# A change to a kernel

A Trainium2 kernel in Tile for eight cores. Each change is traced through the code before it is run; then its result is given, and at the end why.

## The inputs

From the reference program:

~~~python
D_MODEL = 1024
BATCH = 1
SEQ = 512
DEPTH = 1
GRID_W = 64
D_A = D_MODEL
A_BLOCKS = 16
A_BW = D_A // A_BLOCKS
CONV_W = 4
RG_C = 8.0
N_HEADS = 16
HEAD_DIM = 64
D_B = N_HEADS * HEAD_DIM
WIN_R = 8
WIN_C = 16
IN_SPLITS = (D_A, D_A, D_B, D_B, D_B, D_B, D_MODEL, D_MODEL)
IN_COLS = sum(IN_SPLITS)
EPS = 1e-6
kernel_name = "hybrid_rglru_natten_gated_encoder"
_drawn_inputs = setup_float32
def setup_float32(seed: int = 0) -> dict:
    key = jax.random.key(0)
    ks = jax.random.split(key, 26)
    n = lambda k, shp, s: jax.random.normal(k, shp, jnp.float32) * s
    def lam_init(k):
        a0 = jax.random.uniform(k, (DEPTH, D_A), jnp.float32, 0.9, 0.999)
        u = a0 ** (1.0 / RG_C)
        return jnp.log(u) - jnp.log1p(-u)
    return {
        "x": n(ks[0], (BATCH, SEQ, D_MODEL), 1.0),
        "c": n(ks[1], (BATCH, D_MODEL), 1.0),
        "g_pre": 1.0 + n(ks[2], (DEPTH, D_MODEL), 0.02),
        "w_c": n(ks[3], (DEPTH, D_MODEL, 3 * D_MODEL), D_MODEL ** -0.5),
        "b_c": n(ks[4], (DEPTH, 3 * D_MODEL), 0.02),
        "w_in": n(ks[5], (DEPTH, D_MODEL, IN_COLS), D_MODEL ** -0.5),
        "conv_w": n(ks[6], (DEPTH, CONV_W, D_A), CONV_W ** -0.5),
        "conv_b": n(ks[7], (DEPTH, D_A), 0.02),
        "w_r_f": n(ks[8], (DEPTH, A_BLOCKS, A_BW, A_BW), A_BW ** -0.5),
        "b_r_f": n(ks[9], (DEPTH, D_A), 0.02),
        "w_i_f": n(ks[10], (DEPTH, A_BLOCKS, A_BW, A_BW), A_BW ** -0.5),
        "b_i_f": n(ks[11], (DEPTH, D_A), 0.02),
        "lam_f": lam_init(ks[12]),
        "w_r_b": n(ks[13], (DEPTH, A_BLOCKS, A_BW, A_BW), A_BW ** -0.5),
        "b_r_b": n(ks[14], (DEPTH, D_A), 0.02),
        "w_i_b": n(ks[15], (DEPTH, A_BLOCKS, A_BW, A_BW), A_BW ** -0.5),
        "b_i_b": n(ks[16], (DEPTH, D_A), 0.02),
        "lam_b": lam_init(ks[17]),
        "rpb": n(ks[18], (DEPTH, N_HEADS, 2 * WIN_R - 1, 2 * WIN_C - 1), 0.1),
        "w_pa": n(ks[19], (DEPTH, D_A, D_MODEL), D_A ** -0.5),
        "w_pb": n(ks[20], (DEPTH, D_B, D_MODEL), D_B ** -0.5),
        "w_o": n(ks[21], (DEPTH, D_MODEL, D_MODEL), D_MODEL ** -0.5),
        "g_final": 1.0 + n(ks[22], (D_MODEL,), 0.02),
    }
def setup_float32(seed=0):
    import zlib
    import numpy as np
    out = dict(_drawn_inputs(seed))
    spreads = {}
    factors = {'g_pre': 3.217,
     'b_r_f': 41.145,
     'b_i_f': 30.907,
     'b_r_b': 44.594,
     'b_i_b': 30.159,
     'rpb': 8.0,
     'g_final': 7.741}
    for name, (base, spread) in spreads.items():
        noise = np.random.default_rng([zlib.crc32(name.encode()), seed]).standard_normal(out[name].shape)
        drawn = base * np.exp(spread * noise) if base else spread * noise
        out[name] = __import__('jax').numpy.asarray(drawn.astype(out[name].dtype))
    for name, factor in factors.items():
        out[name] = (out[name] * factor).astype(out[name].dtype)
    return out
def setup_inputs():
    return {k: jnp.asarray(v).astype(jnp.bfloat16) for k, v in setup_float32(0).items()}
~~~

## The kernel

This version passes the check below. Lines that stand in the diff are not repeated here, as marked.

~~~python
import numpy as np
import concourse.bass as bass
from concourse import mybir
BF = mybir.dt.bfloat16
F32 = mybir.dt.float32
ACT = mybir.ActivationFunctionType
ALU = mybir.AluOpType
AX = mybir.AxisListType
GROUPS = [list(range(8))]
NEG = -1e30
def input_shard_spec():
    c8 = ("core_a", "core_b", "hbm")
    return {
        "x": (None, c8, None),
        "w_c": (None, None, c8),
        "b_c": (None, c8),
        "conv_w": (None, None, c8),
        "conv_b": (None, c8),
        "w_r_f": (None, c8, None, None),
        "b_r_f": (None, c8),
        "w_i_f": (None, c8, None, None),
        "b_i_f": (None, c8),
        "lam_f": (None, c8),
        "w_r_b": (None, c8, None, None),
        "b_r_b": (None, c8),
        "w_i_b": (None, c8, None, None),
        "b_i_b": (None, c8),
        "lam_b": (None, c8),
        "rpb": (None, c8, None, None),
    }
def _mask_table():
    m = np.full((128, 3, 32), NEG, np.float32)
    for p in range(128):
        cl = 8 * (p // 64) + 7 - p % 8
        for t, lo in enumerate((max(cl, 8), cl, min(cl, 8))):
            m[p, t, lo : lo + 16] = 0.0
    return m.reshape(128, 96)
def kernel(tc, ins, outs):
    nc = tc.nc
    out = outs[0]
    from contextlib import ExitStack
    with ExitStack() as es:
        P = es.enter_context(tc.sbuf_pool(name="sb", bufs=1))
        ps = es.enter_context(tc.psum_pool(name="ps", bufs=3))
# ... lines 45 to 50 stand in the diff
            return ps.tile(list(shape), F32, name=name, tag="acc")
        xs = T([64, 1024], BF, "xs")
# ... lines 53 to 62 stand in the diff
            out=ident[:], in_=ident[:], pattern=[[-1, 128]], compare_op=ALU.is_equal, fill=0.0,
            base=0, channel_multiplier=1,
        )
        one = T([128, 1], F32, "one")
# ... lines 67 to 81 stand in the diff
        w = {s: T([128, 8, 128], BF, f"w_{s}") for s in SEC}
        def load_w(s):
# ... lines 84 to 105 stand in the diff
        nc.scalar.activation(junk[:, 0:640], xs[:, 0:640], ACT.Square, accum_out=ssa[:])
        nc.vector.scalar_tensor_tensor(junk[:, 640:1024], xs[:, 640:1024], 1.0 / 1024, xs[:, 640:1024], ALU.mult,
                                       ALU.mult, accum_out=ssb[:])
# ... lines 109 to 190 stand in the diff
        nc.vector.tensor_tensor(l_m[:], l_m[:], l_n[:], ALU.add)
        for i, f in enumerate((4.0, -4.0, -8.0)):
# ... lines 193 to 199 stand in the diff
        def bias(pr, col, t, w0, n):
            tv = tb[:, 0, 0:1]
            src = bass.AP(tv.tensor, tv.offset + w0, [list(tv.ap[0]), [256, 2], [31, 8], [1, n]])
            nc.vector.tensor_tensor(
                out=bm[:, :, pr, col : col + 8 * n].rearrange("p h (r w) -> p h r w", w=n),
                in0=src,
# ... lines 206 to 229 stand in the diff
            return ap.rearrange("p (r g c) -> p r g c", g=8, c=8)
        def tok(ap, c0, n):
            return ap.rearrange("p (r c) -> p r c", c=64)[:, :, c0 : c0 + n]
        def proj(name, wt_):
            b = bank(f"p_{name}")
            for k in range(8):
                nc.tensor.matmul(b[:], wt_[:, k, :], ht[k][:], start=(k == 0), stop=(k == 7))
            return b
        xap = T([128, 515], BF, "xap")
        nc.gpsimd.memset(xap[:, 0:2], 0.0)
        nc.gpsimd.memset(xap[:, 514:515], 0.0)
        b = proj("xa", w["xa"])
        nc.scalar.activation(xap[:, 2:514], b[:], ACT.Identity)
# ... lines 243 to 262 stand in the diff
        nc.scalar.activation(vT[:, 0:3, :].rearrange("p t (r c) -> p r t c", c=16),
                             tok(b[:], 8, 48).rearrange("p r (t c) -> p r t c", c=16), ACT.Identity)
        nc.vector.tensor_copy(vT[:, 3, :].rearrange("p (g r c) -> p r g c", g=2, c=8), nat(b[:])[:, :, 0:8:7, :])
        VT = ((3, 0), (0, 1), (1, 2), (2, 3))
        ot = ps_o.tile([128, 512], F32, name="ot")
        mx = T([128, 2, 4], F32, "mx")
        rs = T([128, 2, 4], F32, "rs")
        rr = T([128, 2, 4], F32, "rr")
        pe = T([128, 2, 4, 256], BF, "pe")
        pn = T([128, 2, 4, 256], BF, "pn")
        ptT = T([128, 2, 4, 2, 128], BF, "ptT")
        def scores(pr):
            S = []
            for h in range(2):
                S.append(ps_s.tile([128, 2, 256], F32, name="S", tag="S"))
                nc.tensor.matmul(S[h][:].rearrange("p a b -> p (a b)"), ident[:], bm[:, h, pr, :], start=True, stop=True,
                                 skip_group_check=True)
            for i in range(2):
                blk = 2 * pr + i
                if blk == 0:
                    segs = ((0, 0, 8), (128, 8, 16))
                elif blk == 3:
                    segs = ((0, 40, 16), (192, 56, 8))
                else:
                    segs = ((0, 16 * blk - 8, 16), (128, 16 * blk + 8, 16))
                for col, c0, n in segs:
                    for h in range(2):
# ... lines 290 to 318 stand in the diff
                    for h in range(2):
# ... lines 320 to 326 stand in the diff
        z = T([128, 2, 512], F32, "z")
# ... lines 328 to 395 stand in the diff
        for j in range(4):
            for half in range(2):
                nc.tensor.matmul(pg[64 * half : 64 * half + 64, j * 128 : (j + 1) * 128],
                                 gcol[:, 4 * half + j : 4 * half + j + 1].to_broadcast([128, 64]), ident[:],
# ... lines 400 to 412 stand in the diff
        nc.gpsimd.tensor_copy(pair[0:64, 64:128], ident[0:64, 0:64])
        nc.gpsimd.tensor_copy(pair[64:128, 0:64], ident[64:128, 64:128])
        nc.gpsimd.tensor_copy(pair[64:128, 64:128], ident[64:128, 64:128])
        mT = T([128, 8, 64], BF, "mT")
        t1 = T([128, 8, 64], F32, "t1")
        t2 = T([128, 8, 64], F32, "t2")
        for src, wn, tt in ((ybr, "w_pb", t2), (yar, "w_pa", t1)):
            for hf in range(2):
                pp = bank("pp", (128, 4, 64))
                for mm in range(4):
                    for k in range(8):
                        c0 = (4 * hf + mm) * 128
                        nc.tensor.matmul(pp[:, mm, :], wp[wn][:, k, c0 : c0 + 128], src[:, k, :],
                                         start=(k == 0), stop=(k == 7))
                ms = slice(4 * hf, 4 * hf + 4)
                r0 = (4 if tt is t2 else 0) + 2 * hf
                nc.vector.tensor_tensor(tt[:, ms, :], pp[:], sgr[:, r0 : r0 + 2, :, :].rearrange("p r j f -> p (r j) f"),
                                        ALU.mult)
                if tt is t1:
                    nc.vector.tensor_tensor(mT[:, ms, :], t1[:, ms, :], t2[:, ms, :], ALU.add)
        pO = bank("pO")
        for k in range(8):
            for half in range(2):
                nc.tensor.matmul(pO[64 * half : 64 * half + 64, :], mT[:, k, :], wp["w_o"][:, k, 512 * half : 512 * half + 512],
                                 start=(k == 0), stop=(k == 7))
        y1 = T([128, 512], F32, "y1")
        nc.vector.tensor_tensor(y1[:], pO[:], gate[:], ALU.mult)
        y2 = T([128, 512], F32, "y2")
        nc.vector.tensor_tensor(y2[:], y1[:], xr[:], ALU.add)
        ssf = T([128, 1], F32, "ssf")
        junk2 = T([128, 512], F32, "junk2")
        nc.scalar.activation(junk2[:], y2[:], ACT.Square, accum_out=ssf[:])
        pss = bank("pss")
        nc.tensor.matmul(pss[:, 0:1], pair[:], ssf[:], start=True, stop=True)
        sf = T([128, 1], F32, "sf")
        nc.scalar.activation(sf[:], pss[:, 0:1], ACT.Sqrt, scale=1.0 / 1024, bias=eps[:])
        rf = T([128, 1], F32, "rf")
# ... lines 450 to 459 stand in the diff
            (nc.sync, nc.scalar)[half].dma_start(out=out[0, :, c].rearrange("(r t) j -> t r j", t=64), in_=fa[s, :, :])
~~~

## The check

Each version is built for the chip and then run in the instruction-level simulator with its race detector on. The run must end, and the outputs must be finite and agree with the reference within bounds. A version can fail by a data race, a semaphore race, a deadlock, NaN or inf, wrong values, a read of memory that it has not written, or a refusal by the build. The simulator fills memory that was never written with NaN and refuses most reads of bytes that still belong to an earlier tile. Tile gives a tile its slot at its first write; tiles of one tag take their slots in the order in which the code first writes them, while other ready work may be reordered; a deadlock over slots is found when the kernel is built.

## Change 1, to the kernel above

~~~diff
--- before.py
+++ after.py
@@ -45,6 +45,7 @@
         ps_s = es.enter_context(tc.psum_pool(name="ps_s", bufs=2))
         ps_t = es.enter_context(tc.psum_pool(name="ps_t", bufs=2))
         ps_o = es.enter_context(tc.psum_pool(name="ps_o", bufs=1))
+        es.enter_context(tc.manual_schedule())
         def T(shape, dt=F32, name=None):
             return P.tile(shape, dt, name=name)
         def bank(name, shape=(128, 512)):
@@ -53,10 +54,10 @@
         nc.sync.dma_start(out=xs[:], in_=ins["x"][0])
         prm = T([32, 128], BF, "prm")
         nc.scalar.dma_start(out=prm[0:8, :], in_=ins["c"][0].rearrange("(k p) -> k p", p=128))
+        nc.gpsimd.dma_start(out=prm[8:9, :], in_=ins["lam_f"][:, :])
+        nc.gpsimd.dma_start(out=prm[9:10, :], in_=ins["lam_b"][:, :])
         wc = T([128, 8, 384], BF, "wc")
         nc.sync.dma_start(out=wc[:], in_=ins["w_c"][0].rearrange("(k p) n -> p k n", p=128))
-        nc.scalar.dma_start(out=prm[8:16, :], in_=ins["g_pre"][0].rearrange("(k p) -> k p", p=128))
-        nc.scalar.dma_start(out=prm[16:19, :], in_=ins["b_c"][0].rearrange("(k p) -> k p", p=128))
         ident = T([128, 128], BF, "ident")
         nc.gpsimd.memset(ident[:], 1.0)
         nc.gpsimd.affine_select(
@@ -67,15 +68,17 @@
         nc.vector.memset(one[:], 1.0)
         eps = T([128, 1], F32, "eps")
         nc.vector.memset(eps[:], 1e-6)
+        dummy = T([128, 1], F32, "dummy")
+        def table(f):
+            nc.scalar.activation(dummy[:], one[:], f)
+        table(ACT.Sqrt)
         warm = T([128, 512], BF, "warm")
         nc.vector.memset(warm[:], 0.0)
-        dummy = T([128, 1], F32, "dummy")
-        nc.scalar.activation(dummy[:], one[:], ACT.Sqrt)
         def warmup(n):
             b = bank("warm")
             for i in range(n):
                 nc.tensor.matmul(b[:], warm[:, 0:128], warm[:], start=True, stop=True)
-        warmup(6)
+        warmup(4)
         pid = nc.sync.partition_id()
         SEC = {"xa": 0, "za": 1, "q": 2, "k": 3, "v": 4, "zb": 5}
         wv = ins["w_in"][0].rearrange("(k p) n -> p k n", p=128)
@@ -84,22 +87,36 @@
             nc.sync.dma_start(out=w[s][:], in_=wv[:, :, bass.ds(pid * 128 + SEC[s] * 1024, 128)])
         load_w("xa")
         prm2 = T([32, 128], BF, "prm2")
-        nc.gpsimd.dma_start(out=prm2[0:4, :], in_=ins["conv_w"][0])
-        for i, n in enumerate(("conv_b", "lam_f", "lam_b", "b_r_f", "b_i_f", "b_r_b", "b_i_b")):
-            nc.gpsimd.dma_start(out=prm2[4 + i : 5 + i, :], in_=ins[n][:, :])
+        nc.gpsimd.dma_start(out=prm2[8:11, :], in_=ins["b_c"][0].rearrange("(k p) -> k p", p=128))
+        nc.gpsimd.dma_start(out=prm2[0:8, :], in_=ins["g_pre"][0].rearrange("(k p) -> k p", p=128))
         wt = T([128, 4, 64], BF, "wt")
-        for g, n in enumerate(("w_r_f", "w_r_b", "w_i_f", "w_i_b")):
-            nc.sync.dma_start(out=wt[:, g, :], in_=ins[n][0].rearrange("h i j -> (h i) j"))
+        nc.sync.dma_start(out=prm2[11:15, :], in_=ins["conv_w"][0])
+        nc.sync.dma_start(out=prm2[15:16, :], in_=ins["conv_b"][:, :])
+        for i, n in enumerate(("b_r_f", "b_i_f", "b_r_b", "b_i_b")):
+            nc.sync.dma_start(out=prm2[16 + i : 17 + i, :], in_=ins[n][:, :])
+        mtab = nc.inline_tensor(_mask_table(), name="mask_tab")
+        mask = T([128, 3, 32], F32, "mask")
         tb = T([128, 2, 256], BF, "tb")
         nc.vector.memset(tb[:], 0.0)
-        rp = ins["rpb"][0].rearrange("h a b -> (h a b)")
-        for gh in range(2):
-            for h in range(2):
-                src = bass.AP(rp.tensor, rp.offset + h * 465, [[31, 8], [1, 8], [1, 241]])
-                nc.sync.dma_start(out=tb[64 * gh : 64 * gh + 64, h, 8 * gh : 8 * gh + 241], in_=src)
-        mtab = nc.inline_tensor(_mask_table(), name="mask_tab")
-        mask = T([128, 3, 32], F32, "mask")
-        nc.sync.dma_start(out=mask[:].rearrange("p t w -> p (t w)"), in_=mtab[:, :])
+        bd = T([128, 4, 128], BF, "bd")
+        nc.vector.memset(bd[:], 0.0)
+        xn = T([64, 1024], BF, "xn")
+        xta = [T([128, 8, 4, 64], BF, f"xta{i}") for i in range(2)]
+        xt = [T([128, 4, 64], BF, f"xt{i}") for i in range(2)]
+        moda = T([128, 8, 3], F32, "moda")
+        ybr = T([128, 8, 64], BF, "ybr")
+        yar = T([128, 8, 64], BF, "yar")
+        sgr = T([128, 8, 2, 64], BF, "sgr")
+        fa = T([128, 8, 512], BF, "fa")
+        cc = es.enter_context(
+            tc.collective(replica_groups=GROUPS,
+                          shared_outs=[xta[0][:], xta[1][:], moda[:], ybr[:], yar[:], sgr[:], fa[:]], sems=7))
+        def gather(i, dst, src):
+            inc = cc.remote_dma_broadcast_einops(dst, src, remote_sem=cc.sems[i], repeat="R p f -> S p R f")
+            cc.wait_inc(cc.sems[i], inc, acquire=[dst])
+        def a2a(i, dst, src):
+            inc = cc.remote_dma_broadcast_einops(dst, src, remote_sem=cc.sems[i], rearrange="R p S f -> S p R f")
+            cc.wait_inc(cc.sems[i], inc, acquire=[dst])
         junk = T([64, 1024], F32, "junk")
         ssa = T([64, 1], F32, "ssa")
         ssb = T([64, 1], F32, "ssb")
@@ -109,82 +126,98 @@
         nc.vector.tensor_scalar(ssb[:], ssb[:], 1e-6, None, ALU.add)
         sd = T([64, 1], F32, "sd")
         nc.scalar.activation(sd[:], ssa[:], ACT.Sqrt, scale=1.0 / 1024, bias=ssb[:])
+        pt = ps_t.tile([128, 32], BF, name="pt", tag="t")
+        nc.tensor.transpose(pt[:, 0:10], prm[0:10, :], ident[0:10, 0:10])
+        pc = T([128, 16], F32, "pc")
+        nc.vector.tensor_copy(pc[:, 0:10], pt[:, 0:10])
+        th_c = T([128, 8], F32, "th_c")
+        nc.scalar.activation(th_c[:], pc[:, 0:8], ACT.Tanh, scale=0.5)
+        hc = T([128, 8], F32, "hc")
+        nc.vector.tensor_scalar(hc[:], pc[:, 0:8], 0.5, None, ALU.mult)
         rstd = T([64, 1], F32, "rstd")
         nc.vector.reciprocal(rstd[:], sd[:])
-        xn = T([64, 1024], BF, "xn")
-        xta = [T([128, 8, 4, 64], BF, f"xta{i}") for i in range(2)]
-        xt = [T([128, 4, 64], BF, f"xt{i}") for i in range(2)]
         for i in range(2):
             cs = slice(512 * i, 512 * i + 512)
             nc.vector.tensor_scalar(xn[:, cs], xs[:, cs], rstd[:], None, ALU.mult)
+        for i in range(2):
             pxt = ps_t.tile([128, 4, 64], BF, name="pxt", tag="t")
             for k in range(4):
                 c0 = (4 * i + k) * 128
                 nc.tensor.transpose(pxt[:, k, :], xn[:, c0 : c0 + 128], ident[0:64, 0:64])
             nc.vector.tensor_copy(xt[i][:], pxt[:])
-        for i in range(2):
-            with tc.collective(replica_groups=GROUPS, shared_outs=[xta[i][:]], sems=1) as cc:
-                inc = cc.remote_dma_broadcast_einops(
-                    xta[i][:].rearrange("p r k f -> p r (k f)"), xt[i][:].rearrange("p k f -> p (k f)"),
-                    remote_sem=cc.sems[0], repeat="R p f -> S p R f")
-                cc.wait_inc(cc.sems[0], inc, acquire=[xta[i][:]])
-        pt = ps_t.tile([128, 32], BF, name="pt", tag="t")
-        nc.tensor.transpose(pt[:, 0:19], prm[0:19, :], ident[0:19, 0:19])
-        pc = T([128, 32], F32, "pc")
-        nc.vector.tensor_copy(pc[:, 0:19], pt[:, 0:19])
-        th_c = T([128, 8], F32, "th_c")
-        nc.scalar.activation(th_c[:], pc[:, 0:8], ACT.Tanh, scale=0.5)
-        hc = T([128, 8], F32, "hc")
-        nc.vector.tensor_scalar(hc[:], pc[:, 0:8], 0.5, None, ALU.mult)
+            gather(i, xta[i][:].rearrange("p r k f -> p r (k f)"), xt[i][:].rearrange("p k f -> p (k f)"))
         sc = T([128, 8], BF, "sc")
         nc.vector.scalar_tensor_tensor(sc[:], th_c[:], 1.0, hc[:], ALU.add, ALU.mult)
+        pt2 = ps_t.tile([128, 32], BF, name="pt2", tag="t")
         pm = bank("pm")
         for j in range(3):
             for k in range(8):
                 nc.tensor.matmul(pm[:, j : j + 1], wc[:, k, j * 128 : (j + 1) * 128], sc[:, k : k + 1],
                                  start=(k == 0), stop=(k == 7))
+        nc.tensor.transpose(pt2[:, 0:20], prm2[0:20, :], ident[0:20, 0:20])
+        pc2 = T([128, 32], F32, "pc2")
+        nc.vector.tensor_copy(pc2[:, 0:20], pt2[:, 0:20])
         modl = T([128, 3], F32, "modl")
-        nc.vector.tensor_tensor(modl[:], pm[:, 0:3], pc[:, 16:19], ALU.add)
-        moda = T([128, 8, 3], F32, "moda")
-        with tc.collective(replica_groups=GROUPS, shared_outs=[moda[:]], sems=1) as cc:
-            inc = cc.remote_dma_broadcast_einops(moda[:], modl[:], remote_sem=cc.sems[0], repeat="R p f -> S p R f")
-            cc.wait_inc(cc.sems[0], inc, acquire=[moda[:]])
+        nc.vector.tensor_tensor(modl[:], pm[:, 0:3], pc2[:, 8:11], ALU.add)
+        gather(2, moda[:], modl[:])
         mod = moda[:].rearrange("p r f -> p (r f)")
-        warmup(8)
-        def hold(dst, src):
-            nc.vector.tensor_copy(dst, src)
-        hold(w["q"][0:1, 0, 0:1], modl[0:1, 0:1])
-        for s in ("q", "k", "v", "za", "zb"):
-            load_w(s)
-        wg = T([128, 8, 256], BF, "wg")
-        nc.sync.dma_start(out=wg[:], in_=wv[:, :, bass.ds(pid * 256 + 6144, 256)])
-        wp = {n: T([128, 8, 1024], BF, n) for n in ("w_pb", "w_pa", "w_o")}
-        def load_p(n, k, src=None):
-            if src is not None:
-                hold(wp[n][0:1, k, 0:1], src[0:1, 0:1])
-            nc.sync.dma_start(out=wp[n][:, k : k + 2, :],
-                              in_=ins[n][0, 128 * k : 128 * k + 256, :].rearrange("(k p) n -> p k n", p=128))
-        pt2 = ps_t.tile([128, 32], BF, name="pt2", tag="t")
-        nc.tensor.transpose(pt2[:, 0:11], prm2[0:11, :], ident[0:11, 0:11])
-        pc2 = T([128, 16], F32, "pc2")
-        nc.vector.tensor_copy(pc2[:, 0:11], pt2[:, 0:11])
-        dg = T([128, 4, 128], BF, "dg")
-        for j in range(4):
-            nc.vector.tensor_scalar(dg[:, j, :], ident[:], pc2[:, j : j + 1], None, ALU.mult)
-        bd = T([128, 4, 128], BF, "bd")
-        nc.vector.memset(bd[:], 0.0)
-        nc.vector.tensor_copy(bd[0:64, :, 0:64], wt[0:64, :, :])
-        nc.vector.tensor_copy(bd[64:128, :, 64:128], wt[64:128, :, :])
-        hb = T([128, 4], F32, "hb")
-        nc.vector.tensor_scalar(hb[:], pc2[:, 7:11], 0.5, None, ALU.mult)
-        lam = pc2[:, 5:7]
+        warmup(6)
+        lam = pc[:, 8:10]
         l_abs = T([128, 2], F32, "l_abs")
         nc.scalar.activation(l_abs[:], lam, ACT.Abs)
         l_e = T([128, 2], F32, "l_e")
         nc.scalar.activation(l_e[:], l_abs[:], ACT.Exp, scale=-1.0)
         l_n = T([128, 2], F32, "l_n")
         nc.scalar.activation(l_n[:], l_e[:], ACT.Ln, bias=1.0)
-        nc.scalar.activation(dummy[:], one[:], ACT.Exp)
+        table(ACT.Exp)
+        nc.vector.memset(w["q"][0:1, 0, 0:1], 0.0)
+        load_w("q")
+        load_w("k")
+        for g, n in enumerate(("w_r_f", "w_r_b", "w_i_f", "w_i_b")):
+            nc.sync.dma_start(out=wt[:, g, :], in_=ins[n][0].rearrange("h i j -> (h i) j"))
+        load_w("v")
+        rp = ins["rpb"][0].rearrange("h a b -> (h a b)")
+        for gh in range(2):
+            for h in range(2):
+                src = bass.AP(rp.tensor, rp.offset + h * 465, [[31, 8], [1, 8], [1, 241]])
+                nc.sync.dma_start(out=tb[64 * gh : 64 * gh + 64, h, 8 * gh : 8 * gh + 241], in_=src)
+        nc.sync.dma_start(out=mask[:].rearrange("p t w -> p (t w)"), in_=mtab[:, :])
+        load_w("zb")
+        load_w("za")
+        wg = T([128, 8, 256], BF, "wg")
+        nc.sync.dma_start(out=wg[:], in_=wv[:, :, bass.ds(pid * 256 + 6144, 256)])
+        gfin = T([128, 512], BF, "gfin")
+        xr = T([128, 512], BF, "xr")
+        for half in range(2):
+            s = slice(64 * half, 64 * half + 64)
+            c = slice(512 * half, 512 * half + 512)
+            nc.sync.dma_start(out=gfin[s, :], in_=ins["g_final"][c].unsqueeze(0).to_broadcast([64, 512]))
+            nc.sync.dma_start(out=xr[s, :], in_=ins["x"][0, :, c])
+        wp = {n: T([128, 8, 1024], BF, n) for n in ("w_pb", "w_pa", "w_o")}
+        pieces = [(n, k) for n in ("w_pb", "w_pa", "w_o") for k in (0, 2, 4, 6)]
+        def load_p(hold=True):
+            n, k = pieces.pop(0)
+            if hold:
+                nc.vector.memset(wp[n][0:1, k, 0:1], 0.0)
+            nc.sync.dma_start(out=wp[n][:, k : k + 2, :],
+                              in_=ins[n][0, 128 * k : 128 * k + 256, :].rearrange("(k p) n -> p k n", p=128))
+        for _ in range(4):
+            load_p(False)
+        G = T([128, 8], F32, "G")
+        nc.vector.scalar_tensor_tensor(G[:], mod[:, 8:16], 1.0, pc2[:, 0:8], ALU.add, ALU.mult)
+        ht = [T([128, 512], BF, f"ht{k}") for k in range(8)]
+        for k in range(8):
+            o = ht[k][:].rearrange("p (r f) -> p r f", f=64)
+            i = xta[k // 4][:, :, k % 4, :]
+            if k in (1, 3, 6):
+                nc.scalar.activation(o, i, ACT.Identity, scale=G[:, k : k + 1], bias=mod[:, k : k + 1])
+            else:
+                nc.vector.tensor_scalar(o, i, G[:, k : k + 1], mod[:, k : k + 1], ALU.mult, ALU.add)
+        dg = T([128, 4, 128], BF, "dg")
+        for j in range(4):
+            nc.vector.tensor_scalar(dg[:, j, :], ident[:], pc2[:, 11 + j : 12 + j], None, ALU.mult)
+        hb = T([128, 4], F32, "hb")
+        nc.vector.tensor_scalar(hb[:], pc2[:, 16:20], 0.5, None, ALU.mult)
         l_m = T([128, 2], F32, "l_m")
         nc.vector.tensor_scalar(l_m[:], lam, -1.0, 0.0, ALU.mult, ALU.max)
         sp = T([128, 3, 2], F32, "sp")
@@ -193,7 +226,6 @@
             nc.vector.tensor_scalar(sp[:, i, :], l_m[:], f, None, ALU.mult)
         sp4, sp4n, sp8n = (sp[:, i, :] for i in range(3))
         maskb = T([128, 3, 32], BF, "maskb")
-        nc.vector.tensor_copy(maskb[:], mask[:])
         bm = T([128, 2, 2, 512], BF, "bm")
         nc.gpsimd.memset(bm[:, :, 0, 64:128], NEG)
         nc.gpsimd.memset(bm[:, :, 1, 384:448], NEG)
@@ -206,24 +238,6 @@
                 in1=maskb[:, t, w0 : w0 + n].unsqueeze(1).unsqueeze(1).to_broadcast([128, 2, 8, n]),
                 op=ALU.add,
             )
-        bias(0, 0, 0, 8, 8)
-        bias(0, 128, 0, 16, 16)
-        bias(0, 256, 1, 0, 16)
-        bias(0, 384, 1, 16, 16)
-        bias(1, 0, 1, 0, 16)
-        bias(1, 128, 1, 16, 16)
-        bias(1, 256, 2, 0, 16)
-        bias(1, 448, 2, 16, 8)
-        G = T([128, 8], F32, "G")
-        nc.vector.scalar_tensor_tensor(G[:], mod[:, 8:16], 1.0, pc[:, 8:16], ALU.add, ALU.mult)
-        ht = [T([128, 512], BF, f"ht{k}") for k in range(8)]
-        for k in range(8):
-            o = ht[k][:].rearrange("p (r f) -> p r f", f=64)
-            i = xta[k // 4][:, :, k % 4, :]
-            if k in (1, 3, 6):
-                nc.scalar.activation(o, i, ACT.Identity, scale=G[:, k : k + 1], bias=mod[:, k : k + 1])
-            else:
-                nc.vector.tensor_scalar(o, i, G[:, k : k + 1], mod[:, k : k + 1], ALU.mult, ALU.add)
         def rev(ap):
             return ap.rearrange("p (g r c) -> p r g c", g=8, c=8)[:, ::-1, :, ::-1]
         def nat(ap):
@@ -243,20 +257,27 @@
         qt = T([128, 512], BF, "qt")
         b = proj("q", w["q"])
         nc.scalar.activation(rev(qt[:]), nat(b[:]), ACT.Identity, scale=0.125)
+        nc.vector.tensor_copy(bd[0:64, :, 0:64], wt[0:64, :, :])
+        nc.vector.tensor_copy(bd[64:128, :, 64:128], wt[64:128, :, :])
         bc = bank("conv")
         for j in range(4):
             nc.tensor.matmul(bc[:], dg[:, j, :], xap[:, j : j + 512], start=(j == 0), stop=(j == 3))
         xc = T([128, 512], BF, "xc")
-        nc.vector.tensor_scalar(xc[:], bc[:], pc2[:, 4:5], None, ALU.add)
+        nc.vector.tensor_scalar(xc[:], bc[:], pc2[:, 15:16], None, ALU.add)
         kt = T([128, 512], BF, "kt")
         b = proj("k", w["k"])
         nc.vector.tensor_copy(kt[:], b[:])
         tg = T([128, 4, 512], F32, "tg")
         HB = (0, 2, 1, 3)
         for g in range(4):
-            b = bank(f"g{g}")
+            b = bank(f"g{g}") if g < 2 else ps_s.tile([128, 512], F32, name=f"g{g}", tag="S")
             nc.tensor.matmul(b[:], bd[:, g, :], xc[:], start=True, stop=True)
             nc.scalar.activation(tg[:, g, :], b[:], ACT.Tanh, scale=0.5, bias=hb[:, HB[g] : HB[g] + 1])
+        nc.vector.tensor_copy(maskb[:], mask[:])
+        bias(0, 0, 0, 8, 8)
+        bias(0, 128, 0, 16, 16)
+        bias(0, 256, 1, 0, 16)
+        bias(0, 384, 1, 16, 16)
         vs = T([128, 4, 128], BF, "vs")
         vT = T([128, 4, 128], BF, "vT")
         b = proj("v", w["v"])
@@ -290,29 +311,32 @@
                         hs_ = slice(64 * h, 64 * h + 64)
                         nc.tensor.matmul(S[h][:, i, col : col + 8 * n], qt[hs_, 128 * blk : 128 * blk + 128],
                                          tok(kt[hs_, :], c0, n), start=False, stop=True, skip_group_check=True)
-            for h in range(2):
-                bs = slice(2 * pr, 2 * pr + 2)
-                nc.vector.tensor_reduce(mx[:, h, bs], S[h][:], AX.X, ALU.max, negate=True)
-                for i in range(2):
-                    blk = 2 * pr + i
-                    nc.scalar.activation(pe[:, h, blk, :], S[h][:, i, :], ACT.Exp, bias=mx[:, h, blk : blk + 1],
-                                         accum_out=rs[:, h, blk : blk + 1])
-                nc.vector.reciprocal(rr[:, h, bs], rs[:, h, bs])
-                for i in range(2):
-                    blk = 2 * pr + i
-                    nc.vector.tensor_scalar(pn[:, h, blk, :], pe[:, h, blk, :], rr[:, h, blk : blk + 1], 0.5,
-                                            ALU.mult, ALU.mult)
+            return S
+        def rowmax(S, pr, h):
+            nc.vector.tensor_reduce(mx[:, h, 2 * pr : 2 * pr + 2], S[h][:], AX.X, ALU.max, negate=True)
+        def expo(S, pr, h):
+            for i in range(2):
+                blk = 2 * pr + i
+                nc.scalar.activation(pe[:, h, blk, :], S[h][:, i, :], ACT.Exp, bias=mx[:, h, blk : blk + 1],
+                                     accum_out=rs[:, h, blk : blk + 1])
+        def norm(pr, h):
+            bs = slice(2 * pr, 2 * pr + 2)
+            nc.vector.reciprocal(rr[:, h, bs], rs[:, h, bs])
+            for i in range(2):
+                blk = 2 * pr + i
+                nc.vector.tensor_scalar(pn[:, h, blk, :], pe[:, h, blk, :], rr[:, h, blk : blk + 1], 0.5,
+                                        ALU.mult, ALU.mult)
+        def flip(pr, h):
+            pT = ps_t.tile([128, 4, 128], BF, name="pT", tag="t")
+            for i in range(2):
+                for t in range(2):
+                    nc.tensor.transpose(pT[:, 2 * i + t, :], pn[:, h, 2 * pr + i, 128 * t : 128 * t + 128], ident[:])
+            o = ptT[:, h, 2 * pr : 2 * pr + 2, :, :].rearrange("p a b q -> p (a b) q")
+            if h == 0:
+                nc.vector.tensor_copy(o, pT[:])
+            else:
+                nc.scalar.activation(o, pT[:], ACT.Identity)
         def weigh(pr):
-            for h in range(2):
-                pT = ps_t.tile([128, 4, 128], BF, name="pT", tag="t")
-                for i in range(2):
-                    for t in range(2):
-                        nc.tensor.transpose(pT[:, 2 * i + t, :], pn[:, h, 2 * pr + i, 128 * t : 128 * t + 128], ident[:])
-                o = ptT[:, h, 2 * pr : 2 * pr + 2, :, :].rearrange("p a b q -> p (a b) q")
-                if h == 0:
-                    nc.vector.tensor_copy(o, pT[:])
-                else:
-                    nc.scalar.activation(o, pT[:], ACT.Identity)
             for i in range(2):
                 blk = 2 * pr + i
                 for t in range(2):
@@ -320,7 +344,6 @@
                         hs_ = slice(64 * h, 64 * h + 64)
                         nc.tensor.matmul(ot[hs_, blk * 128 : (blk + 1) * 128], vs[:, VT[blk][t], hs_],
                                          ptT[:, h, blk, t, :], start=(t == 0), stop=(t == 1))
-        scores(0)
         a = T([128, 2, 512], F32, "a")
         a2 = T([128, 2, 512], F32, "a2")
         th = T([128, 2, 512], F32, "th")
@@ -328,68 +351,89 @@
         m = T([128, 2, 512], F32, "m")
         u = T([128, 2, 512], F32, "u")
         hs = T([128, 2, 512], F32, "hs")
-        for d in range(2):
+        def decay(d):
             dd = slice(d, d + 1)
             nc.scalar.activation(th[:, d, :], tg[:, d, :], ACT.Tanh, scale=sp4[:, dd], bias=sp4[:, dd])
             nc.scalar.activation(a2[:, d, :], tg[:, d, :], ACT.Exp, scale=sp8n[:, dd], bias=sp8n[:, dd])
+        def decay1(d):
+            dd = slice(d, d + 1)
             nc.scalar.activation(a[:, d, :], tg[:, d, :], ACT.Exp, scale=sp4n[:, dd], bias=sp4n[:, dd])
-        def silu2(s):
-            b = proj(s, w[s])
+        def inject(d):
+            nc.vector.scalar_tensor_tensor(m[:, d, :], tg[:, 2 + d, :], 1.0, xc[:], ALU.add, ALU.mult)
+        def zstep(d):
+            nc.vector.scalar_tensor_tensor(z[:, d, :], a2[:, d, :], 1.0, th[:, d, :], ALU.add, ALU.mult)
+        def silu2(s, b):
             t = T([128, 512], F32, f"t_{s}")
             nc.scalar.activation(t[:], b[:], ACT.Tanh, scale=0.5)
             o = T([128, 512], F32, f"s_{s}")
             nc.vector.scalar_tensor_tensor(o[:], t[:], 1.0, b[:], ALU.add, ALU.mult)
             return o
-        szb = silu2("zb")
+        S0 = scores(0)
+        rowmax(S0, 0, 0)
+        rowmax(S0, 0, 1)
+        inject(0)
+        inject(1)
         pv = ps_t.tile([128, 4, 128], BF, name="pv", tag="t")
         for t in range(4):
             nc.tensor.transpose(pv[:, t, :], vT[:, t, :], ident[:])
+        pzb = proj("zb", w["zb"])
+        expo(S0, 0, 0)
+        expo(S0, 0, 1)
+        norm(0, 0)
         nc.vector.tensor_copy(vs[:], pv[:])
-        scores(1)
+        norm(0, 1)
+        decay(0)
+        bias(1, 0, 1, 0, 16)
+        bias(1, 128, 1, 16, 16)
+        bias(1, 256, 2, 0, 16)
+        bias(1, 448, 2, 16, 8)
+        zstep(0)
+        S1 = scores(1)
+        flip(0, 0)
+        flip(0, 1)
+        load_p()
+        rowmax(S1, 1, 0)
+        rowmax(S1, 1, 1)
+        decay(1)
+        load_p()
+        expo(S1, 1, 0)
+        expo(S1, 1, 1)
+        norm(1, 0)
+        norm(1, 1)
+        zstep(1)
+        load_p()
         weigh(0)
-        sza = silu2("za")
-        for d in range(2):
-            nc.vector.scalar_tensor_tensor(m[:, d, :], tg[:, 2 + d, :], 1.0, xc[:], ALU.add, ALU.mult)
-            nc.vector.scalar_tensor_tensor(z[:, d, :], a2[:, d, :], 1.0, th[:, d, :], ALU.add, ALU.mult)
+        pza = proj("za", w["za"])
+        flip(1, 0)
+        flip(1, 1)
         weigh(1)
-        def a2a(dst, src, name):
-            with tc.collective(replica_groups=GROUPS, shared_outs=[dst], sems=1) as cc:
-                inc = cc.remote_dma_broadcast_einops(dst, src, remote_sem=cc.sems[0], rearrange="R p S f -> S p R f")
-                cc.wait_inc(cc.sems[0], inc, acquire=[dst])
-        def by_row(t):
-            return t[:].rearrange("p (s f) -> p s f", f=64)
+        szb = silu2("zb", pzb)
+        decay1(0)
+        decay1(1)
         yb = T([128, 512], BF, "yb")
         nc.vector.tensor_tensor(nat(yb[:]), rev(ot[:]), nat(szb[:]), ALU.mult)
-        ybr = T([128, 8, 64], BF, "ybr")
-        a2a(ybr[:], by_row(yb), "ybr")
+        a2a(3, ybr[:], yb[:].rearrange("p (s f) -> p s f", f=64))
+        sza = silu2("za", pza)
+        nc.scalar.activation(z[:], z[:], ACT.Sqrt, scale=1.0 / 16)
+        table(ACT.Sigmoid)
         sg = T([128, 8, 2, 64], BF, "sg")
-        tgg = T([128, 2, 512], F32, "tgg")
         for j in range(2):
             b = proj(f"g_{j}", wg[:, :, 128 * j : 128 * j + 128])
-            nc.scalar.activation(tgg[:, j, :], b[:], ACT.Tanh, scale=0.5)
-            nc.gpsimd.tensor_scalar(sg[:, :, j, :], tgg[:, j, :].rearrange("p (s f) -> p s f", f=64), 0.5, 0.5,
-                                    ALU.mult, ALU.add)
-        sgr = T([128, 8, 2, 64], BF, "sgr")
-        nc.scalar.activation(z[:], z[:], ACT.Sqrt, scale=1.0 / 16)
-        for d in range(2):
-            nc.vector.tensor_tensor(u[:, d, :], z[:, d, :], m[:, d, :], ALU.mult)
+            nc.scalar.activation(sg[:, :, j, :], b[:].rearrange("p (s f) -> p s f", f=64), ACT.Sigmoid)
+        load_p()
+        nc.vector.tensor_tensor(u[:, 0, :], z[:, 0, :], m[:, 0, :], ALU.mult)
         nc.vector.tensor_tensor_scan(hs[:, 0, :], a[:, 0, :], u[:, 0, :], 0.0, ALU.mult, ALU.add)
+        load_p()
+        nc.vector.tensor_tensor(u[:, 1, :], z[:, 1, :], m[:, 1, :], ALU.mult)
         nc.vector.tensor_tensor_scan(hs[:, 1, ::-1], a[:, 1, ::-1], u[:, 1, ::-1], 0.0, ALU.mult, ALU.add)
+        load_p()
         hsum = T([128, 512], F32, "hsum")
         nc.vector.tensor_tensor(hsum[:], hs[:, 0, :], hs[:, 1, :], ALU.add)
         ya = T([128, 512], BF, "ya")
         nc.vector.tensor_tensor(ya[:], hsum[:], sza[:], ALU.mult)
-        yar = T([128, 8, 64], BF, "yar")
-        a2a(yar[:], by_row(ya), "yar")
-        a2a(sgr[:].rearrange("p r j f -> p r (j f)"), sg[:].rearrange("p r j f -> p r (j f)"), "sgr")
-        for k in (0, 2, 4, 6):
-            load_p("w_pb", k)
-        load_p("w_pa", 0, tgg[:, 0, :])
-        for k in (2, 4, 6):
-            load_p("w_pa", k)
-        load_p("w_o", 0, hsum)
-        for k in (2, 4, 6):
-            load_p("w_o", k)
+        a2a(4, yar[:], ya[:].rearrange("p (s f) -> p s f", f=64))
+        a2a(5, sgr[:].rearrange("p r j f -> p r (j f)"), sg[:].rearrange("p r j f -> p r (j f)"))
+        load_p()
         gcol = T([128, 8], BF, "gcol")
         nc.vector.tensor_copy(gcol[:], mod[:, 16:24])
         pg = bank("pg")
@@ -400,13 +444,7 @@
                                  start=True, stop=True)
         gate = T([128, 512], F32, "gate")
         nc.scalar.activation(gate[:], pg[:], ACT.Identity)
-        gfin = T([128, 512], BF, "gfin")
-        xr = T([128, 512], BF, "xr")
-        for half in range(2):
-            s = slice(64 * half, 64 * half + 64)
-            c = slice(512 * half, 512 * half + 512)
-            nc.sync.dma_start(out=gfin[s, :], in_=ins["g_final"][c].unsqueeze(0).to_broadcast([64, 512]))
-            nc.sync.dma_start(out=xr[s, :], in_=ins["x"][0, :, c])
+        table(ACT.Sqrt)
         pair = T([128, 128], F32, "pair")
         nc.gpsimd.memset(pair[:], 0.0)
         nc.gpsimd.tensor_copy(pair[0:64, 0:64], ident[0:64, 0:64])
@@ -450,10 +488,7 @@
         nc.vector.reciprocal(rf[:], sf[:])
         fin = T([128, 512], BF, "fin")
         nc.vector.scalar_tensor_tensor(fin[:], y2[:], rf[:], gfin[:], ALU.mult, ALU.mult)
-        fa = T([128, 8, 512], BF, "fa")
-        with tc.collective(replica_groups=GROUPS, shared_outs=[fa[:]], sems=1) as cc:
-            inc = cc.remote_dma_broadcast_einops(fa[:], fin[:], remote_sem=cc.sems[0], repeat="R p f -> S p R f")
-            cc.wait_inc(cc.sems[0], inc, acquire=[fa[:]])
+        gather(6, fa[:], fin[:])
         for half in range(2):
             s = slice(64 * half, 64 * half + 64)
             c = slice(512 * half, 512 * half + 512)
~~~

### Trace

1. The diff in order.
 - `tc.manual_schedule()` is entered.
 - `prm` now has rows 0-7 c, 8-9 lam. `b_c`, `g_pre`, `conv_w`, `conv_b` and the four gate biases go to `prm2` rows 0-19.
 - `table(f)` writes `dummy`; warmups shrink.
 - `mask`, `tb`, `bd`, `xn`, `xta`, `xt`, `moda`, `ybr`, `yar`, `sgr` and `fa` are declared early. One collective has `sems=7`, with helpers `gather` and `a2a`.
 - The `pt` transpose (10 columns) moves up; `pt2` has 20 columns.
 - Loads of w, `wt`, `tb`, `mask`, `wg`, `gfin` and `xr` are reordered. `load_p` pops from a `pieces` list.
 - `G`, `dg` and `hb` are re-indexed. `bd` copies, `maskb` and `bias` calls move later.
 - Gates g2 and g3 use tag `S`.
 - Attention splits into `rowmax`, `expo`, `norm`, `flip` and `weigh`; the recurrence into `decay`, `decay1`, `inject` and `zstep`.
 - `sg` comes from `ACT.Sigmoid`; `tgg` goes. The last gather uses semaphore 6.

2. Do the parameter columns still name the right values? `prm2` rows: g_pre 0-7, b_c 8-10, conv_w 11-14, conv_b 15, biases 16-19. Readers: `pc2[:, 0:8]` in `G`, `pc2[:, 8:11]` in `modl`, `pc2[:, 11 + j : 12 + j]` in `dg`, `pc2[:, 15:16]` in `xc`, `pc2[:, 16:20]` in `hb`. Biases load as r_f, i_f, r_b, i_b, and `HB = (0, 2, 1, 3)` still maps gates r_f, r_b, i_f, i_b. `lam = pc[:, 8:10]` matches rows 8 and 9. All agree.

3. Semaphores: gathers use 0, 1 (xta), 2 (moda), 6 (fa); a2a uses 3 (ybr), 4 (yar), 5 (sgr). That is seven distinct indices, each with one send and one wait, so no increment of one transfer can meet another's wait. Each `wait_inc` follows its own send in the text, and all cores carry the same text. No cross-core circle shows.

4. PSUM slots. Banks are 3 + 2 + 2 + 1 = 8. Tag `S`: g2, g3, S0 h0, S0 h1, S1 h0, S1 h1. The tanh reads of g2 and g3 precede `scores(0)`; both `expo(S0, 0, h)` calls precede `S1 = scores(1)`. Tag `t`: pt, pxt, pxt, pt2, pv, then four pT. `pv` is released by `nc.vector.tensor_copy(vs[:], pv[:])`, before `flip(0, 0)`. Tag `acc`: `pzb` stays live across `pza`, two of three slots; both are read by `silu2` before `g_0` and `g_1` need more than one free slot. In the written order every slot wait points backwards, which closes the deadlock question.

5. Accumulation. The Trainium skill's PSUM page says a first matmul clears bits over the whole bank in the quadrants it writes. In `weigh`, each blk finishes t=0 and t=1 before the next blk starts, and the two h groups lie in different partition halves. The score groups seed by the identity matmul with `start=True`, then add with `start=False`; S[0] and S[1] are separate tiles. Sound.

6. Moved reads. `bias(0, ...)` reads `tb` and `maskb`; the `tb` and `mask` DMAs and the `maskb` copy come earlier. `bd` copies follow the `wt` DMAs. `bias(1, ...)` precedes `scores(1)`. `zstep(d)` follows `decay(d)`; the square root of `z` follows both zsteps; `decay1` supplies `a` before the scans; `inject` supplies `m`. `flip(pr, h)` fills `ptT` before `weigh(pr)`. Each has its writer.

7. Sigmoid: the old path gave 0.5·tanh(x/2)+0.5, equal to sigmoid(x). Input is PSUM, output bf16 SBUF, a legal ScalarE operand pair.

8. Is every piece of the projection weights loaded? `pieces = [(n, k) for n in ("w_pb", "w_pa", "w_o") for k in (0, 2, 4, 6)]` has 12 entries, and each `load_p` does one `pieces.pop(0)`. The DMA writes `wp[n][:, k : k + 2, :]`, two k planes.
 - `for _ in range(4): load_p(False)`: pops 1-4, all of w_pb.
 - After `flip(0, 1)`: pop 5, (w_pa, 0).
 - After `decay(1)`: pop 6, (w_pa, 2).
 - After `zstep(1)`: pop 7, (w_pa, 4).
 - After the Sigmoid loop: pop 8, (w_pa, 6).
 - After the first `tensor_tensor_scan`: pop 9, (w_o, 0).
 - After the second scan: pop 10, (w_o, 2).
 - After `a2a(5, ...)`: pop 11, (w_o, 4).
 No twelfth call appears. The omitted kernel lines are those that stand in the diff, and the remaining hunks (`table(ACT.Sqrt)`, `gather(6, ...)`) hold none. The old code loaded (w_o, 6) in `for k in (2, 4, 6): load_p("w_o", k)`, which is removed.

9. Could planes 6 and 7 of `w_o` be written otherwise? The hold memset touches only `wp[n][0:1, k, 0:1]` for a popped k, so not k=6. `wp["w_o"]` is its own tile and not a collective output. Nothing writes planes 6 and 7. The reader is `nc.tensor.matmul(pO[...], mT[:, k, :], wp["w_o"][:, k, 512 * half : 512 * half + 512], ...)` over `range(8)`. Trips k=0 to 5 read loaded planes; k=6, half=0 reads 128 partitions × 512 columns that no instruction wrote, on every core.

10. Remaining: `gfin` and `xr` load before use; `gate` comes from `pg` before `y1`; `fa` is sent and acquired before the output DMAs. No fault is added there.

11. Weighing: the only fault found is the twelfth piece. It is certain on every schedule, since it is a count of calls. It is met at the pO matmul with k=6; the NaN that it would carry into `y1` and `fin` comes after that read. The forecast is a failure by a read of never-written SBUF, with NaN in the output as its consequence.

Verdict before the run: it reads memory that it has not written, or goes out of bounds (chance of passing: 3 in 100).

### Result

The version read memory that it had not written, or went out of bounds.

~~~text
concourse.bass_interp.WorkerFailure: Worker process crashed during simulation: 1 (exit code 1), 2 (exit code 1), 3 (exit code 1), 4 (exit code 1), 5 (exit code 1), 6 (exit code 1), 7 (exit code 1), 8 (exit code 1)
Worker 1 raised RuntimeError: Attempt to read data for sbuf tensor w_o_282 (id: 54) accessed memory that's uninitialized
(The other workers' errors are in this exception's `raised`, and on stderr.)
~~~

## Trying a fix

Steps 8 and 9 found it: all eight workers crashed, and worker 1's printed message names `w_o_282`, the tile `wp["w_o"]`. Twelve `pieces` meet eleven `load_p` calls, leaving `("w_o", 6)` in the list. One more call must precede the `pO` matmuls; beside the last one it keeps the staged order.

~~~diff
--- before.py
+++ after.py
@@ -435,4 +435,5 @@
         a2a(5, sgr[:].rearrange("p r j f -> p r (j f)"), sg[:].rearrange("p r j f -> p r (j f)"))
         load_p()
+        load_p()
         gcol = T([128, 8], BF, "gcol")
         nc.vector.tensor_copy(gcol[:], mod[:, 16:24])
~~~

The count becomes 4 + 8 = 12, so the last pop is `("w_o", 6)` and its DMA fills planes 6 and 7 before the `pO` matmuls read them. The tile, its size and the semaphores stay as they were. The added memset touches only bytes that this DMA then overwrites, in the same order as for the other pieces. What remains is a value error or a race in the last gather, which the early crash could have hidden; the trace gives no sign of either. Chance of passing: 90 in 100.

The patched version passed the check.

The run confirms that one more pop, of `("w_o", 6)`, was all that the check lacked; the patched version was not run on a chip. The patch cures the fault and gives up no part of the change. A fifth pop in `for _ in range(4)` would also bring the count to twelve. The forecast's "in the same order as for the other pieces" is too wide: the first four use `load_p(False)` and have no memset.

## Why change 1 failed

The rule, that a read of never-written SBUF such as this matmul's is refused, comes from the check and the message. The message gives the tile, not the plane; k=6 follows from the code.

The kernel before the change was protected by `for k in (2, 4, 6):` with `load_p("w_o", k)`.

A chip would be harmed too (not run): the weights of those two planes never reach SBUF, so the sum uses whatever bytes lie there.

The trace in hindsight. Step 8 decided it, and its count of calls is correct. Step 9 led from the missing piece to the read that the run refused.

The failing run stopped at the read, so the NaN in the output named in step 11 was not reached. The patched version, differing by one call, passed. For the simulator only, that bears out the closures in steps 2 to 7 and 10 on column indices, semaphores, slots, accumulation, moved reads and Sigmoid. Nothing decisive rested on left-out lines: the printed diff hunks hold every `load_p` call.

To carry over. Where a change replaces loops of explicit loads by calls scattered through the code that pop from a shared list, count the calls against the list's length, and check that the last entry is loaded before its consumer reads it.
